# A change to a kernel

A Trainium2 kernel in raw Bass. Each change is traced through the code before it is run; then its result is given, and at the end why.

## The inputs

From the reference program:

~~~python
D_MODEL = 1024
BATCH = 1
SEQ = 256
DEPTH = 2
HEAD_DIM = 64
ROPE_THETA = 10000.0
RMS_EPS = 1e-6
QBLK = 128
NEG_INF = -1e30
GRID_W = 64
NA_HEADS = 8
NA_ROWS = 8
NA_COLS = 16
NA_WIDTH = NA_HEADS * HEAD_DIM
MLA_HEADS = 8
MLA_Q_RANK = 256
MLA_KV_RANK = 128
MLA_NOPE = 64
MLA_ROPE = 32
MLA_V = 64
DIL_PAIRS = ((128, 1), (512, 4), (2048, 16))
DIL_GROUPS = len(DIL_PAIRS)
DIL_HEADS = D_MODEL // HEAD_DIM
D_FF = 4 * D_MODEL
N_EVEN = (DEPTH + 1) // 2
N_ODD = DEPTH // 2
EVEN_IN = 3 * NA_WIDTH + MLA_Q_RANK + MLA_KV_RANK + MLA_ROPE
EVEN_MIX = NA_WIDTH + MLA_HEADS * MLA_V
ODD_IN = DIL_GROUPS * 3 * DIL_HEADS * HEAD_DIM
ODD_MIX = DIL_HEADS * HEAD_DIM
N_A = DEPTH // 2
N_B = DEPTH - N_A
MEM_LEN = 256
MEM_HEADS = 4
MEM_HEAD_DIM = D_MODEL // 8
MEM_WIDTH = MEM_HEADS * MEM_HEAD_DIM
CONV_DIM = D_MODEL
CONV_WIDTH = 3
FOX_HEADS = 8
FOX_HEAD_DIM = D_MODEL // FOX_HEADS
FOX_WIDTH = FOX_HEADS * FOX_HEAD_DIM
D_FF_2 = ((8 * D_MODEL // 3 + 255) // 256) * 256
def setup_inputs(seed=0):
    out = dict(first_inputs(seed))
    for name, value in second_inputs(seed + 1).items():
        if name != "x":
            out[name + "_2"] = value
    return out
def setup_inputs(seed=0):
    import zlib
    import numpy as np
    out = dict(_drawn_inputs(seed))
    spreads = {}
    factors = {'ev_q_norm': 3.533,
     'ffn_norm_2': 3.611,
     'mem_norm_2': 8.0,
     'kv_norm_2': 8.0,
     'final_norm_2': 2.714}
    for name, (base, spread) in spreads.items():
        noise = np.random.default_rng([zlib.crc32(name.encode()), seed]).standard_normal(out[name].shape)
        drawn = base * np.exp(spread * noise) if base else spread * noise
        out[name] = __import__('jax').numpy.asarray(drawn.astype(out[name].dtype))
    for name, factor in factors.items():
        out[name] = (out[name] * factor).astype(out[name].dtype)
    return out
~~~

## The kernel

This version passes the check below. Parts that the changes do not touch are left out, as marked.

~~~python
from contextlib import ExitStack
import numpy as np
import concourse.bass as bass
from concourse import mybir
F32 = mybir.dt.float32
F32R = mybir.dt.float32r
ALU = mybir.AluOpType
ACT = mybir.ActivationFunctionType
AXIS = mybir.AxisListType
P = 128
S = 256
TT = S // P
# ... lines 13 to 44 left out
NGAIN = _at
# ... lines 46 to 151 left out
def build_program(nc, a, out):
# ... lines 153 to 170 left out
    with ctx:
        def sb(name, shape, dt=F32):
            return ctx.enter_context(nc.sbuf_tensor(name, shape, dt))
        def sem(name):
            return ctx.enter_context(nc.semaphore(name))
# ... lines 176 to 181 left out
        X = sb("X", [P, TT, D])
        K = sb("K", [P, NCONST])
        G = sb("G", [P, NGAIN])
# ... lines 185 to 189 left out
        U = sb("U", [P, 23040])
        PS = ctx.enter_context(nc.psum_tensor("PS", [P, 8, 512], F32))
# ... lines 192 to 196 left out
        def region(at, n):
            return U[:, at:at + n]
        H0 = 0
        XS = region(0, 2 * D).rearrange("p (t n) -> p t n", t=TT)
        R = dict(na_qk=2048, na_v=4096, mla_qn=5120, mla_kn=6656, latent=8192, lat_s=9024,
                 c=9792, mla_v=10560, mla_qT=11584, mla_kT=13632, na_bias=15680,
                 sm=18752, pt=20800, kpe=22848)
        MEM = region(16384, 2 * D).rearrange("p (t n) -> p t n", t=TT)
        MEM_S = region(18432, 2 * D).rearrange("p (t n) -> p t n", t=TT)
# ... lines 206 to 213 left out
        FBIAS = P + S
# ... lines 215 to 266 left out
        s_soft = sem("s_soft")
        s_exp = sem("s_exp")
        s_norm = sem("s_norm")
        s_pt = sem("s_pt")
        s_pte = sem("s_pte")
# ... lines 272 to 279 left out
        def head(what, h):
            if what == "na":
                pb = 64 * (h % 2)
                q = region(R["na_qk"] + (h // 2) * S, S)[pb:pb + 64, :]
                k = region(R["na_qk"] + (4 + h // 2) * S, S)[pb:pb + 64, :]
                v = lambda g, kt: region(R["na_v"] + kt * 512 + h * 64, 64)
                y = H0 + (h // 2) * S
                return dict(G=1, q=[q], k=[k], v=v, y_at=y, pb=pb, scale=64 ** -0.5, masked=1.0, bias="na", R=R, h=h)
            if what == "mla":
                pb = 64 * (h % 2)
                q = region(R["mla_qT"] + h * S, S)[0:96, :]
                k = region(R["mla_kT"] + h * S, S)[0:96, :]
                v = lambda g, kt: region(R["mla_v"] + kt * 512 + h * 64, 64)
                y = H0 + (4 + h // 2) * S
                return dict(G=1, q=[q], k=[k], v=v, y_at=y, pb=pb, scale=96 ** -0.5, bias=None, R=R, h=h)
            if what == "dil":
# ... lines 296 to 301 left out
                return dict(G=3, q=q, k=k, v=v, y_at=y, pb=pb, scale=64 ** -0.5, masked=64 ** -0.5, bias="dil", R=RD, h=h)
            if what == "fox":
# ... lines 304 to 307 left out
                return dict(G=1, q=[q], k=[k], v=v, y_at=y, pb=0, scale=1.0, masked=1.0, bias="fox", R=RB, h=h)
# ... lines 309 to 313 left out
            return dict(G=1, q=[q], k=[k], v=v, y_at=y, pb=0, scale=1.0 if l else P ** -0.5, bias=None, R=RB, h=h)
        heads, units, n_groups = [], [], 0
# ... lines 316 to 318 left out
        for st in stages:
            st["h0"] = h_count
            if st["kind"] == "attend":
                st["a0"] = len(heads)
                st["paired"] = st["name"] in ("even", "dilated")
                st["size"] = 2 if st["paired"] else 1
                st["u0"] = len(units)
                st["units"] = range(len(units), len(units) + len(st["what"]) // st["size"])
                units += [range(len(heads) + i, len(heads) + i + st["size"])
                          for i in range(0, len(st["what"]), st["size"])]
                late = (st["u"] - 1) % 2
                st["free"], st["taken"] = 2 - 2 * late, 2 * late
                for what, h in st["what"]:
                    e = head(what, h)
                    e["i"], e["free"], e["taken"] = len(heads) - st["a0"], st["free"], st["taken"]
                    e["distinct"] = st["name"] == "memory0"
                    e["unit"] = next(u for u in st["units"] if len(heads) in units[u])
                    e["slot"] = len(heads) - units[e["unit"]][0]
                    e["paired"] = st["paired"]
                    e["parts"] = 2 if e["G"] == 3 else 1
                    e["w"] = 2 * S if e["G"] == 3 else S
                    used = DIL_W if e["G"] == 3 else S
                    e["cols"] = ([slice(0, P), slice(P, P + S)] if what == "fox" else
                                 [slice(t * e["w"], t * e["w"] + used) for t in range(TT)])
                    if e["parts"] == 2:
                        first = n_groups - 2 * e["slot"]
                        e["group"] = [first + e["slot"] + 1, first + e["slot"] + 3]
                    else:
                        e["group"] = [n_groups + 1]
                    n_groups += e["parts"]
                    heads.append(e)
                h_count += len(st["what"])
            elif st["kind"] == "up" and st["dest"] == "h":
                h_count += st["n"]
            elif st["kind"] == "glu":
                h_count += st["n"] // 2
            elif st["kind"] == "mla_turn":
                h_count += 3
            elif st["kind"] in ("norm", "mem_scale", "final"):
                st["i"] = n_norm - st.get("again", False)
                if not st.get("again") and st.get("t") != 0:
                    n_norm += 2 if st.get("twice") else 1
            if st["kind"] == "norm":
                n_rows += st["rows"]
                n_factors += 2 * bool(st["factor"])
# ... lines 364 to 366 left out
            if st["kind"] == "conv" or st.get("post") == "copy":
                n_sums += st["n"]
            st["x0"] = x_count
            if st["kind"] in ("down", "final") or st.get("twice"):
                x_count += 4
        stages[0]["led"] = stages[0]["raised"] = False
        for st, after in zip(stages, stages[1:]):
            st["lone"] = st["kind"] == "norm" and not st["fill"]
            after["led"] = st["lone"]
            after["raised"] = (st["kind"] == "norm" and st["rows"] and not st["twice"]
                               and st is not stages[0]) or st["kind"] == "fill" or after.get("latents", False)
        last_score, last_pt = {}, {}
        for n, e in enumerate(heads):
            u, i = e["unit"], e["slot"]
            free, taken = e["free"], e["taken"]
            e["o_bank"] = taken if e["G"] == 3 else taken + u % 2
            e["score_banks"] = ((4 + 2 * i, 5 + 2 * i) if e["G"] == 3 else
                                (4 + 2 * (u % 2) + i,) if e["paired"] else
                                (4 + e["i"] if e["distinct"] else 4 + e["i"] % 3,))
            e["score_prev"] = [last_score[b] for b in e["score_banks"] if b in last_score]
            for b in e["score_banks"]:
                last_score[b] = n
            banks = (((free, taken + 1), (free + 1, free))[i] if e["G"] == 3 else
                     (free + i if e["paired"] else free + e["i"] % 2,))
            e["pt_prev"], e["pt"] = [], []
            for g, b in enumerate(banks):
                e["pt_prev"].append(last_pt.get(b))
                last_pt[b] = e["group"][g]
                if e["G"] == 3 and (i, g) == (1, 1):
                    e["pt_prev"][g] = heads[n - 1]["group"][0]
                e["pt"].append(PS[:, b, 0:(2 - g) * S])
            b = e["score_banks"]
            e["scores"] = PS[:, b[0]:b[-1] + 1, :].rearrange("p b n -> p (b n)")
            width = e["w"] * TT
            at = e["R"]["sm"]
            if e["G"] == 3:
                e["probs"] = region(at + i * width, width) if u % 2 == 0 else T[:, i * width:(i + 1) * width]
                e["ptile"] = [region(e["R"]["pt"] + (2 * i + g) * 512, (2 - g) * S) for g in range(2)]
                e["pt_free"] = u
            elif e["paired"]:
                e["probs"] = region(at + (2 * (u % 2) + i) * width, width)
                e["ptile"] = [region(e["R"]["pt"] + (2 * (u % 2) + i) * 512, 512)]
                e["pt_free"] = u - 1
            else:
                e["probs"] = region(at + (e["i"] % 3) * width, width) if e["i"] % 3 < 2 else T1
                e["ptile"] = [region(e["R"]["pt"] + (n % 2) * 512, 512)]
                e["pt_free"] = u - 1
            back = n - 2 * 2 if e["paired"] else n - 3
            e["probs_back"] = back if back >= 0 and heads[back]["paired"] == e["paired"] else None
            if e["probs_back"] is None and n >= 4:
                e["probs_back"] = n - 3
            r = 8 + 8 * (n % 4 if e["paired"] else n % 3)
            e["mx"], e["z"], e["rz"] = ST[:, r:r + 2], ST[:, r + 2:r + 4], ST[:, r + 4:r + 6]
        k_norm = k_turn = n_glu = n_staged = n_cross = 0
        for n, st in enumerate(stages):
            if st["kind"] in ("norm", "mem_turn"):
                st["turn"] = k_turn
                k_turn += st.get("blocks") != (0, 1)
# ... lines 425 to 428 left out
            if st["kind"] in ("up", "glu", "conv") or (st.get("fill") or {}).get("what") == "k":
# ... lines 430 to 433 left out
            if st["kind"] == "down":
# ... lines 435 to 440 left out
                st["each"] = before["kind"] == "glu" or before.get("dest") == "h"
# ... lines 442 to 445 left out
        def e_out_done(n):
            for st in stages:
                if st["kind"] == "attend" and st["a0"] <= n < st["a0"] + len(st["what"]):
                    return st["h0"] + n - st["a0"] + 1
        def raw_count(g, slot):
            if isinstance(g, int):
                return 16 * (g // 2 + 1)
            return g * 8 + (16 if slot == 0 else 8)
        def down_src(st, j):
            if st["src"] == "c":
                at = R["c"] + (0 if st["name"] == "uq" else 2 * S)
# ... lines 457 to 459 left out
        tokens_in = lambda st, x: x.rearrange("p (j r) -> p r j", r=RES) if st.get("by_residue") else x
        tokens_out = lambda st, x: x.rearrange("p (r j) -> p r j", r=RES) if st.get("by_residue") else x
        halves = lambda h: slice(h * (CH // 2), (h + 1) * (CH // 2))
        starts = lambda i, s=0: isinstance(i, int) and i == 0 and s == 0
        def after_first(engine, n, body, first=1):
            for i in range(first):
                body(i)
            repeat(engine, n - first, lambda i: body(i + first))
# ... lines 468 to 471 left out
        def _(sp):
            for t in range(TT):
                sp.dma_start(X[:, t, :], a["x"][0, t * P:(t + 1) * P, :]).then_inc(x_in[t], 16)
            def load(g, slot, src, ks, n):
# ... lines 476 to 479 left out
                dst = W_raw[:, slot, 0:ks * n].rearrange("p (k n) -> p k n", k=ks)
                sp.dma_start(dst, src).then_inc(raw_full[slot], 16)
# ... lines 482 to 545 left out
        def _(pe):
# ... lines 547 to 637 left out
            def down_half(st, j, t, last_half):
                down_chunk(st, st["g"] + j, st["staged0"] + j + 1, (st["g"] + j) % 2, j == 0,
                           j == st["n"] - 1, (t,), last_half)
            def turn_rows(x, b):
                for k in (2 * b, 2 * b + 1):
                    for t in range(TT):
                        at = (k % 2) * S + t * P
                        last = tr(PS[:, 4 + b, at:at + P], x[:, t, k * P:(k + 1) * P], ident)
# ... lines 646 to 654 left out
            def spread(st):
                pe.wait_ge(n_rstd, 2 * st["norm"]["i"] + (4 if st["norm"]["twice"] else 2))
                pe.wait_ge(n_lo, xn_ready + 4)
                for t in range(TT):
                    last = mm(PS[:, 4, t * P:(t + 1) * P], rstd_of(t).to_broadcast([P, P]), ident,
# ... lines 660 to 662 left out
            def scores(u):
                both = [heads[n] for n in units[u]]
                for e in both:
                    for prev in e["score_prev"]:
                        if heads[prev]["bias"]:
                            pe.wait_ge(s_soft, prev + 1)
                        else:
                            pe.wait_ge(s_exp, 2 * prev + 2)
                for t in range(TT):
                    for e in both:
                        at = e["cols"][t].start
                        n = min(S, e["cols"][t].stop - at)
                        last = mm(e["scores"][:, at:at + n], e["q"][0][:, t * P:(t + 1) * P],
                                  e["k"][0][:, 0:n], start=True, stop=True)
                for t, g, half in [x for x in runs if x[1] < both[0]["G"]]:
                    rows, own = slice(half * RUN, (half + 1) * RUN), t * P + half * RUN
                    for e in both:
                        at = e["cols"][t].start + S + ((g - 1) ^ half) * RUN
                        last = mm(e["scores"][rows, at:at + RUN], e["q"][g][:, own:own + RUN],
                                  e["k"][g][:, own:own + RUN], start=True, stop=True)
                last.then_inc(s_score, 1)
            def transposes(n, parts=None):
                e = heads[n]
                pe.wait_ge(s_norm, n + 1)
                for part in range(e["parts"]) if parts is None else parts:
                    if e["pt_prev"][part]:
                        pe.wait_ge(s_pte, e["pt_prev"][part])
                    for i in range(2 - part):
                        for t in range(TT):
                            at = e["cols"][t].start + part * S + i * P
                            if at >= e["cols"][t].stop:
                                continue
                            last = tr(e["pt"][part][:, i * S + t * P:i * S + (t + 1) * P],
                                      e["probs"][:, at:at + P], ident)
                    last.then_inc(s_pt, 1)
            def values(u):
                both = [heads[n] for n in units[u]]
                back = 1 if both[0]["G"] == 3 else 2
                if u >= back:
                    pe.wait_ge(h_done, e_out_done(units[u - back][-1]))
                for e in both:
                    d = (64 if e["paired"] else P)
                    e["o"] = PS[e["pb"]:e["pb"] + d, e["o_bank"], 0:S]
                pe.wait_ge(s_pte, both[-1]["group"][0])
                for kt in range(TT):
                    for e in both:
                        skip = P if kt and e["bias"] == "fox" else 0
                        last = mm(e["o"][:, skip:], e["v"](0, kt),
                                  e["ptile"][0][:, kt * S + skip:(kt + 1) * S],
                                  start=kt == 0, stop=kt == TT - 1 and e["parts"] == 1)
                if both[0]["parts"] == 2:
                    pe.wait_ge(s_pte, both[-1]["group"][1])
                    for t in range(TT):
                        for half in range(2):
                            own = slice(t * P + half * RUN, t * P + (half + 1) * RUN)
                            for e in both:
                                last = mm(e["o"][:, own], e["v"](1 + half, t), e["ptile"][1][:, own],
                                          start=False, stop=t == TT - 1 and half == 1)
                last.then_inc(s_pv, 1)
            def open_attention(st):
# ... lines 723 to 727 left out
                for u in st["units"][:opened(st)]:
                    scores(u)
            def turn_sums():
                pe.wait_ge(f_sum, 1)
                for q in range(TT):
                    last = mm(PS[:, 4, q * 8:q * 8 + 8], f_cum[:, q * P:(q + 1) * P], ident[0:8, 0:8],
# ... lines 734 to 739 left out
            def turn_heads(src, bank, hs):
                for h in hs:
                    for t in range(TT):
                        at = (h % 2) * S + t * P
                        last = tr(PS[0:96, bank + h // 2, at:at + P],
                                  region(src + t * 768 + h * 96, 96), ident)
                last.then_inc(mla_t, 1)
            pe.wait_ge(warm, 1)
            def idle_work(n):
                for _ in range(n):
                    mm(PS[:, 0, :], T[:, 0:P], T[:, 0:512], start=True, stop=True)
# ... lines 751 to 753 left out
            for st in stages:
# ... lines 755 to 775 left out
                elif kind in ("up", "glu"):
                    def body(i, ss=(0, 1)):
                        for s in ss:
# ... lines 779 to 784 left out
                            up_chunk(g0 + 2 * i + s, u0 + 2 * i + s, slots[s], pairs[s],
                                     first=s == 0 and (starts(i) or not st["raised"]),
# ... lines 787 to 846 left out
                elif kind == "down":
                    if st["hosted"]:
                        early = {"memory0": 2, "fox": 2}.get(st["after_attend"]["name"], 1)
                        if early == 2:
                            down_half(st, 1, 1, True)
# ... lines 852 to 870 left out
                elif kind == "mla_turn":
                    pe.wait_ge(mla_p, 1)
                    pe.wait_ge(r_kept, 1)
                    lat = region(R["lat_s"], 768)
                    for b in range(3):
                        for t in range(TT):
                            last = tr(PS[:, 4 + b // 2, (b % 2) * S + t * P:(b % 2) * S + (t + 1) * P],
                                      lat[:, t * 384 + b * P:t * 384 + (b + 1) * P], ident)
                    last.then_inc(mla_t, 1)
                elif kind == "mla_k":
                    pe.wait_ge(mla_p, 2)
                    for b in range(2):
                        acc_free(u0 + b)
                        turn_heads(R["mla_kn"], 2 * pairs[b] - 2 * b, range(4 * b, 4 * b + 4))
                elif kind == "attend":
                    a0, m = st["a0"], len(st["what"])
                    us, then = st["units"], st["next_down"]
                    def accumulators_read():
                        pe.wait_ge(acc_read, u0)
                        if st["paired"]:
                            pe.wait_ge(v_kept, st["v_kept"])
                    if st["name"] == "even":
                        for u in us:
                            for n_ in units[u]:
                                transposes(n_)
                            if u + 2 in us:
                                scores(u + 2)
                            if u == us[0]:
                                accumulators_read()
                            if u >= us[-2]:
# ... lines 901 to 920 stand in the diff
                        down_half(then, 0, 0, False)
                        accumulators_read()
                        scores(us[2])
                        scores(us[3])
                        values(us[0])
                        values(us[1])
                        down_half(then, 1, 0, False)
                        transposes(a0 + 2)
                        transposes(a0 + 3)
                        down_half(then, 0, 1, True)
                        values(us[2])
                        values(us[3])
                    else:
                        transposes(a0)
                        scores(us[3])
                        for u in us:
                            if u + 1 in us:
                                transposes(units[u + 1][0])
                            if u + 4 in us:
                                scores(u + 4)
                            if u == us[0]:
                                accumulators_read()
                            if u == us[-4]:
                                pe.wait_ge(s_soft, units[us[-2]][0] + 1)
                                down_half(then, 0, 0, False)
                            if u == us[-3]:
                                down_half(then, 1, 0, False)
                            if u == us[-2]:
                                down_half(then, 0, 1, True)
                            values(u)
        @block.scalar
        def _(act):
            A = nc.scalar.activation
            def split_hi(g, slot, hs=(0, 1)):
                if not isinstance(g, int) or g >= 2:
                    act.wait_ge(chunk_done, g - 1)
                act.wait_ge(raw_full[slot], raw_count(g, slot))
                for h in hs:
                    A(W_hi[:, slot, halves(h)], W_raw[:, slot, halves(h)],
                      ACT.Copy).then_inc(w_hi, 1)
            def ahead(g, slot):
                if not isinstance(g, int) or g + 1 < G_TOTAL:
                    split_hi(g + 1, 1 - slot)
            def cross(g, u, pair, times=1.0):
# ... lines 965 to 967 left out
                A(T0[:, pair, :].rearrange("p (f t) -> p f t", f=2),
                  PS[:, 2 * pair:2 * pair + 2, S:2 * S], ACT.Copy, scale=times).then_inc(cross_out, 1)
            def square(st, t, again=0):
# ... lines 971 to 974 left out
                src, junk = (MEM, MEM_S) if st["kind"] == "mem_scale" else (X, XS)
                for b in range(2):
# ... lines 977 to 981 left out
                    A(junk[:, t, n], src[:, t, n], ACT.Square, scale=D ** -0.5,
                      accum_out=ST[:, 2 * t + b:2 * t + b + 1]).then_inc(n_sq, 1)
            def keep_rows(st):
                act.wait_ge(r_rows, st["n_rows"])
                A(RR[:], PS[:, 4, 0:S], ACT.Copy, scale=st["norm"]["times"]).then_inc(r_kept, 1)
            def round_xs(st, dst, bank, blocks):
                for b in blocks:
                    act.wait_ge(n_tr, 4 * st["turn"] + b + 1)
                    for k in (2 * b, 2 * b + 1):
                        last = A(tokens_out(st, dst[:, k, 0, :]),
                                 tokens_in(st, PS[:, bank + b, (k % 2) * S:(k % 2 + 1) * S]),
                                 ACT.Copy, scale=G[:, st["gain"] + k:st["gain"] + k + 1])
# ... lines 994 to 997 left out
            def stage_hi(st, j, g, slot, early=False):
                if st["src"] == "c":
# ... lines 1000 to 1002 left out
                elif st.get("hosted"):
# ... lines 1004 to 1011 left out
                if not early or st["src"] == "c":
                    act.wait_ge(chunk_done, g - 1)
                A(SX[:, slot, 0, 0:st["ks"] * S], down_src(st, j), ACT.Copy).then_inc(st_hi, 1)
            def exps(n):
                e = heads[n]
                act.wait_ge(s_soft, n + 1)
                for t in range(TT):
                    src = e["probs"] if e["bias"] else e["scores"]
                    A(e["probs"][:, e["cols"][t]], src[:, e["cols"][t]], ACT.Exp,
                      bias=e["mx"][:, t:t + 1], scale=-1.0 if e["bias"] else e["scale"],
                      accum_out=e["z"][:, t:t + 1]).then_inc(s_exp, 1)
            def keep_pt(n, parts=None):
                e = heads[n]
                for g in range(e["parts"]) if parts is None else parts:
                    act.wait_ge(s_pt, e["group"][g])
                    if e["pt_free"] > 0:
                        act.wait_ge(s_pv, e["pt_free"])
                    A(e["ptile"][g], e["pt"][g], ACT.Copy).then_inc(s_pte, 1)
            act.dma_start(K[:, 0:FIRST], a["const"][:, 0:FIRST]).then_inc(first_in, 16)
            act.dma_start(G[:], a["gains"]).then_inc(first_in, 16)
            act.wait_ge(warm, 1)
            A(ST[:, 60:61], T[:, 0:1], ACT.Square)
            act.wait_ge(first_in, 32)
            for st in stages:
                g0, u0, n, kind = st["g"], st["u"], st["n"], st["kind"]
                slots, pairs = (g0 % 2, (g0 + 1) % 2), (u0 % 2, (u0 + 1) % 2)
                if kind == "final":
                    for t in range(TT):
                        square(st, t)
                elif kind == "norm":
                    if g0 and not st["again"]:
                        square(st, 0)
                    if st["fill"]:
                        ahead(g0, slots[0])
# ... lines 1046 to 1072 left out
                elif kind in ("up", "conv", "natural"):
                    def body(i, ss=(0, 1)):
                        for s in ss:
                            if st.get("dest") == "na_v" and s == 1:
                                act.wait_ge(mla_t, 4)
                                A(region(R["mla_qT"], 2048)[0:96, :],
                                  PS[0:96, 4:8, :].rearrange("p b n -> p (b n)"),
                                  ACT.Copy).then_inc(mla_a, 1)
# ... lines 1081 to 1084 left out
                            if kind == "up" and s == 1 and st.get("next_attend"):
                                if st["next_attend"]["name"] == "memory0":
                                    stage_early(st["next_attend"]["next_down"])
                                exps(st["next_attend"]["a0"])
                                exps(st["next_attend"]["a0"] + 1)
                            if kind != "natural":
                                cross(g0 + 2 * i + s, u0 + 2 * i + s, pairs[s], st.get("times", 1.0))
                    early = st.get("next_down")
# ... lines 1093 to 1106 left out
                elif kind == "glu":
                    def body(i):
                        for s in range(2):
                            if not (st["led"] and starts(i, s)):
                                ahead(g0 + 2 * i + s, slots[s])
                            if s == 0 and sums_in(st, i):
                                act.wait_ge(f_a, 2)
                                A(f_abs, f_abs, ACT.Ln, bias=1.0).then_inc(f_a, 1)
                            if st.get("sums") and isinstance(i, int) and i + s == 1:
                                A(ST[:, 60 + i:61 + i], G[:, 0:1], ACT.Silu)
                            if s == 1:
# ... lines 1118 to 1121 left out
                                A(T3, T1, ACT.Silu).then_inc(silu_out, 1)
                            cross(g0 + 2 * i + s, u0 + 2 * i + s, pairs[s])
                    if st.get("sums"):
                        act.wait_ge(f_v, 1)
                        A(f_abs, f_abs, ACT.Exp, scale=-1.0).then_inc(f_a, 1)
# ... lines 1127 to 1131 left out
                elif kind == "dilated_in":
                    def keep(i, b):
                        act.wait_ge(rope_tr, 4 * i + b + 1)
                        at = i * DIL_SIZE + (DIL0 + (b // 2) * 2048 + (b % 2) * 1024)
                        A(U[:, bass.ds(at, 1024)],
                          PS[:, 4 + 2 * (b % 2):6 + 2 * (b % 2), :].rearrange("p b n -> p (b n)"),
                          ACT.Copy).then_inc(rope_kept, 1)
# ... lines 1139 to 1160 left out
                elif kind == "forget":
                    ahead(g0, slots[0])
                    act.wait_ge(chunk_done, g0 + 1)
                    A(f_cum, PS[0:8, 2 * pairs[0], S:2 * S], ACT.Copy).then_inc(f_a, 1)
                elif kind == "mla_in":
                    act.wait_ge(acc_read, st["u"])
                    lat = region(R["latent"], 832)
                    for t in range(TT):
                        A(T1[:, t * 256:(t + 1) * 256], lat[:, t * 416:t * 416 + 256], ACT.Square,
                          accum_out=ST[:, 4 + t:5 + t])
                        last = A(T2[:, t * 256:t * 256 + P], lat[:, t * 416 + 256:t * 416 + 384],
# ... lines 1172 to 1175 left out
                elif kind == "attend":
                    a0, m = st["a0"], len(st["what"])
                    us, then = st["units"], st["next_down"]
                    def keep_unit(u):
                        for n_ in units[u]:
                            keep_pt(n_)
                    def exps_unit(u):
                        for n_ in units[u] if u in us else ():
                            exps(n_)
                    if st["name"] == "even":
                        exps_unit(us[0])
                        act.wait_ge(chunk_done, g0)
                        A(region(R["na_v"] + 512, 512), PS[:, st["taken"] + 1, :], ACT.Copy,
                          scale=rstd_of(1)).then_inc(v_kept, 1)
                        keep_unit(us[0])
                        exps_unit(us[1])
                        exps_unit(us[2])
                        for u in us[1:]:
                            keep_unit(u)
                            exps_unit(u + 2)
                            if u == us[-4]:
                                stage_early(then)
                            if u == us[-2]:
                                ahead(then["g"], then["g"] % 2)
                    elif st["name"] == "dilated":
                        exps_unit(us[0])
                        act.wait_ge(chunk_done, g0)
                        for half in range(2):
                            rows = slice(half * RUN, (half + 1) * RUN)
                            to = slice((1 - half) * RUN, (2 - half) * RUN)
                            A(region(DIL0 + (1 + half) * DIL_SIZE + 4096 + 1024 + 512, 512)[to, :],
# ... lines 1207 to 1216 stand in the diff
                                ahead(then["g"], then["g"] % 2)
                    elif st["name"] == "memory0":
                        keep_unit(us[0])
                        keep_unit(us[1])
                        ahead(then["g"], then["g"] % 2)
                        exps_unit(us[2])
                        exps_unit(us[3])
                        keep_unit(us[2])
                        keep_unit(us[3])
                    else:
                        for u in us:
                            keep_unit(u)
                            exps_unit(u + 2)
                            if u == us[-5]:
                                stage_early(then)
                            if u == us[-4]:
                                ahead(then["g"], then["g"] % 2)
        @block.vector
        def _(dve):
# ... lines 1236 to 1241 left out
            def split_lo(g, slot, hs=(0, 1)):
                for h in hs:
                    dve.wait_ge(w_hi, 2 * g + h + 1)
                    V.tensor_tensor(W_lo[:, slot, halves(h)], W_raw[:, slot, halves(h)],
                                    W_hi[:, slot, halves(h)], ALU.subtract).then_inc(w_lo, 1)
            def ahead(g, slot):
                if not isinstance(g, int) or g + 1 < G_TOTAL:
                    split_lo(g + 1, 1 - slot)
            def add_halves(st, dst, u, pair):
                dve.wait_ge(cross_out, u - st["u"] + st["cross0"] + 1)
                if st.get("times"):
                    return V.scalar_tensor_tensor(dst.rearrange("p (f t) -> p f t", f=2),
                                                  PS[:, 2 * pair:2 * pair + 2, 0:S], st["times"],
                                                  T0[:, pair, :].rearrange("p (f t) -> p f t", f=2),
                                                  ALU.mult, ALU.add)
                return V.tensor_tensor(dst.rearrange("p (f t) -> p f t", f=2),
                                       PS[:, 2 * pair:2 * pair + 2, 0:S],
                                       T0[:, pair, :].rearrange("p (f t) -> p f t", f=2), ALU.add)
            def by_rows(dst, n):
                dve.wait_ge(up_sum, n)
                v = dst.rearrange("p (f t) -> p f t", f=2)
                return V.tensor_tensor(v, v, RR[:].unsqueeze(1).to_broadcast([P, 2, S]), ALU.mult)
            def rest_xs(st, dst, bank, b):
                dve.wait_ge(n_hi, 4 * st["turn"] + b + 1)
                for k in (2 * b, 2 * b + 1):
                    last = V.scalar_tensor_tensor(
                        tokens_out(st, dst[:, k, 1, :]),
                        tokens_in(st, PS[:, bank, (k % 2) * S:(k % 2 + 1) * S]),
                        G[:, st["gain"] + k:st["gain"] + k + 1], tokens_out(st, dst[:, k, 0, :]),
                        ALU.mult, ALU.subtract)
                return last
            def soft(n):
                e = heads[n]
                dve.wait_ge(s_score, e["unit"] + 1)
                if e["probs_back"] is not None:
                    back = heads[e["probs_back"]]
                    dve.wait_ge(s_pt, back["group"][-1])
                sc = e["scores"].rearrange("p (t n) -> p t n", t=2)
                if e["bias"] is None and e["scale"] == 1.0:
                    V.tensor_reduce(e["mx"], sc, AXIS.X, ALU.max, negate=True).then_inc(s_soft, 1)
                    return
                if e["bias"] is None:
                    link(V.tensor_reduce(e["mx"], sc, AXIS.X, ALU.max, negate=True))
                    V.tensor_scalar(e["mx"], e["mx"], e["scale"], None,
                                    ALU.mult).then_inc(s_soft, 1)
# ... lines 1287 to 1300 left out
                last.then_inc(s_soft, 1)
            def normalise(n):
                e = heads[n]
                dve.wait_ge(s_exp, 2 * n + 2)
                link(V.reciprocal(e["rz"], e["z"]))
                for t in range(TT):
                    pr = e["probs"][:, e["cols"][t]]
                    last = V.tensor_scalar(pr, pr, e["rz"][:, t:t + 1], None, ALU.mult)
                last.then_inc(s_norm, 1)
            def output(u):
# ... lines 1311 to 1317 left out
                V.tensor_copy(y, o).then_inc(h_done, len(units[u]))
# ... lines 1319 to 1348 left out
            def fox_mask(part):
                dve.wait_ge(ck_in, 32)
                for t, hs in (((0, range(6)), (0, range(6, 8))), ((1, range(3)),), ((1, range(3, 6)),),
                              ((1, range(6, 8)),))[part]:
                    n_keys = P * (t + 1)
                    dst = region(fox_bias_at[hs[0]], len(hs) * FBIAS).rearrange(
# ... lines 1355 to 1375 left out
            for st in stages:
# ... lines 1377 to 1390 left out
                elif kind in ("norm", "fill"):
# ... lines 1392 to 1408 left out
                    if st.get("fill"):
# ... lines 1410 to 1414 left out
                        else:
                            dve.wait_ge(chunk_done, g0 + 1)
                            dst = region(at, 1024).rearrange("p (t n) -> p t n", t=2)
# ... lines 1418 to 1423 left out
                elif kind == "up":
# ... lines 1425 to 1427 left out
                    def body(i, ss=(0, 1)):
                        for s in ss:
# ... lines 1430 to 1437 left out
                            dst = U[:, bass.ds(at + c * 512, 512)]
                            if st["post"] == "copy":
                                add_halves(st, dst, u0 + c, pairs[s]).then_inc(up_sum, 1)
                                if starts(i, s):
                                    dve.wait_ge(r_kept, rows_at)
                                by_rows(dst, st["sum0"] + c + 1).then_inc(acc_read, 1)
# ... lines 1444 to 1455 left out
                elif kind == "glu":
                    def body(i):
# ... lines 1458 to 1480 left out
                        if sums_in(st, i):
                            dve.wait_ge(f_turn, 1)
                            V.tensor_copy(ST[:, 32:48], PS[:, 4, 0:16]).then_inc(f_col, 1)
# ... lines 1484 to 1569 left out
                elif kind == "conv":
                    for c in range(4):
                        for part in range(3):
# ... lines 1573 to 1579 left out
                            dst = (conv_b[:, c % 2, :], T1, T2)[part]
                            add_halves(st, dst, u0 + j, (u0 + j) % 2).then_inc(up_sum, 1)
# ... lines 1582 to 1584 left out
                            by_rows(dst, st["sum0"] + j + 1).then_inc(acc_read, 1)
                elif kind == "down":
# ... lines 1587 to 1599 left out
                    for t in range(TT):
# ... lines 1601 to 1623 left out
                        else:
# ... lines 1625 to 1627 left out
                            V.tensor_copy(region(R["mla_v"] + t * 512, 512)
                                          .rearrange("p (h d) -> p h d", h=8),
                                          yh[:, :, 64:128]).then_inc(x_new, 2)
                    if st["after"] == "q":
                        dve.wait_ge(x_new, st["x0"] + 4)
                        for t in range(TT):
                            q = region(R["mla_qn"] + t * 768, 768).rearrange("p (h d) -> p h d", h=8)
                            rope32(q[:, :, 64:96], q[:, :, 64:96], t, 8, t == TT - 1)
                    if st["after"] == "kv":
                        for t in range(TT):
                            kn = region(R["mla_kn"] + t * 768, 768).rearrange("p (h d) -> p h d", h=8)
# ... lines 1639 to 1641 left out
                elif kind == "mla_turn":
                    dve.wait_ge(mla_t, 1)
                    for b in range(3):
                        col = GAINS["q_norm"] + b if b < 2 else GAINS["ckv_norm"]
                        V.tensor_scalar(region(R["c"] + b * S, S),
                                        PS[:, 4 + b // 2, (b % 2) * S:(b % 2 + 1) * S],
                                        G[:, col:col + 1], None, ALU.mult).then_inc(h_done, 1)
                elif kind == "mla_k":
                    window_bias(range(0, 4))
                    for b in range(2):
                        dve.wait_ge(mla_t, 2 + b)
                        V.tensor_copy(region(R["mla_kT"] + b * 1024, 1024)[0:96, :],
                                      PS[0:96, 2 * pairs[b]:2 * pairs[b] + 2, :]
                                      .rearrange("p b n -> p (b n)")).then_inc(acc_read, 1)
                    window_bias(range(4, 8))
                elif kind == "forget":
# ... lines 1658 to 1660 left out
                    V.tensor_tensor(f_z, PS[0:8, 2 * pairs[0], 0:S], f_cum, ALU.add).then_inc(acc_read, 1)
                    dve.wait_ge(acc_read, u0 + 1)
                    link(V.tensor_tensor(f_z, f_z, RR[0:8, :], ALU.mult))
                    link(V.tensor_scalar(f_z, f_z, G[0:8, GAINS["b_f"]:GAINS["b_f"] + 1], None, ALU.add))
                    V.tensor_scalar(f_min, f_z, 0.0, None, ALU.min)
                    V.scalar_tensor_tensor(f_abs, f_z, -1.0, f_z, ALU.mult, ALU.max).then_inc(f_v, 1)
                elif kind == "attend":
                    a0, m = st["a0"], len(st["what"])
                    us, then = st["units"], st["next_down"]
                    def normalise_unit(u):
                        for n_ in units[u]:
                            normalise(n_)
                    def soft_unit(u):
                        for n_ in units[u] if u in us else ():
                            soft(n_)
                    def second_chunk():
                        ahead(then["g"], then["g"] % 2)
                    if st["name"] == "even":
                        soft_unit(us[1])
                        for u in us:
                            if u + 1 in us:
                                normalise_unit(u + 1)
                            if u > us[0]:
                                output(u - 1)
                            soft_unit(u + 2)
                        second_chunk()
# ... lines 1687 to 1696 stand in the diff
                        second_chunk()
                        dve.wait_ge(conv_cu_done, 4)
                        soft_unit(us[2])
                        soft_unit(us[3])
                        output(us[0])
                        output(us[1])
                        normalise_unit(us[2])
                        normalise_unit(us[3])
                        output(us[2])
                        output(us[3])
                    else:
                        soft_unit(us[2])
                        soft_unit(us[3])
                        for u in us:
                            if u > us[0] and u + 1 in us:
                                normalise_unit(u + 1)
                            if u + 1 == us[-2]:
                                second_chunk()
                            if u > us[0]:
                                soft_unit(u + 3)
# ... lines 1717 to 1719 left out
        def _(pool):
# ... lines 1721 to 1734 left out
            nc.gpsimd.tensor_tensor(G[:, both], G[:, both], G[:, GAINS["final"]:GAINS["final"] + KD],
                                    ALU.mult)
            for st in stages:
# ... lines 1738 to 1774 left out
                if kind == "down":
                    def body(i, js=(0, 1)):
                        for s in js:
                            j, slot = 2 * i + s, (g0 + s) % 2
# ... lines 1779 to 1796 left out
                elif st.get("sums"):
# ... lines 1798 to 1804 left out
                    for h in range(8):
                        for t in range(TT):
                            dst = region(fox_bias_at[h] + t * P, P * (t + 1))
# ... lines 1808 to 1810 left out
                elif kind == "conv":
# ... lines 1812 to 1817 left out
                    then = next(x for x in stages if x["name"] == "a_out")
                    for c in range(4):
                        if c == 3:
                            for j in range(2):
                                slot = (then["g"] + j) % 2
                                pool.wait_ge(st_hi, then["staged0"] + j + 1)
# ... lines 1824 to 1829 left out
                        for tap in (2, 1, 0):
                            dst = conv_acc if tap == 2 else conv_tap
# ... lines 1832 to 1917 left out
~~~

## The check

Each version is built for the chip and then run in the instruction-level simulator with its race detector on. The run must end, and the outputs must be finite and agree with the reference within bounds. A version can fail by a data race, a semaphore race, a deadlock, NaN or inf, wrong values, a read of memory that it has not written, or a refusal by the build. The simulator fills memory that was never written with NaN and refuses most reads of bytes that still belong to an earlier tile.

## Change 1, to the kernel above

~~~diff
--- before.py
+++ after.py
@@ -901,20 +901,22 @@
                                 down_half(then, 0, u % 2, u == us[-1])
                             values(u)
                     elif st["name"] == "dilated":
+                        scores(us[1])
                         for u in us:
-                            if u + 1 in us:
-                                scores(u + 1)
-                            else:
-                                pe.wait_ge(s_soft, a0 + m)
-                                down_half(then, 0, 0, False)
                             for part in range(2):
                                 if part and u == us[0]:
                                     accumulators_read()
                                 for n_ in units[u]:
                                     transposes(n_, (part,))
-                            if u == us[-1]:
-                                down_half(then, 0, 1, True)
-                            values(u)
+                            if u > us[0]:
+                                values(u - 1)
+                            if u + 2 in us:
+                                scores(u + 2)
+                            else:
+                                if u == us[-2]:
+                                    pe.wait_ge(s_soft, a0 + m)
+                                down_half(then, 0, u - us[-2], u == us[-1])
+                        values(us[-1])
                     elif st["name"] == "memory0":
                         transposes(a0)
                         transposes(a0 + 1)
@@ -1207,10 +1209,10 @@
                               PS[rows, st["taken"] + 1, :], ACT.Copy,
                               scale=rope_rstd(1)[rows, :]).then_inc(v_kept, 1)
                         for u in us:
+                            exps_unit(u + 1)
                             for part in range(2):
                                 for n_ in units[u]:
                                     keep_pt(n_, (part,))
-                            exps_unit(u + 1)
                             if u == us[-3]:
                                 stage_early(then)
                             if u == us[-2]:
@@ -1687,10 +1689,13 @@
                         output(us[-1])
                     elif st["name"] == "dilated":
                         for u in us:
+                            soft_unit(u + 1)
+                            if u + 1 in us:
+                                normalise(units[u + 1][0])
                             if u > us[0]:
-                                normalise_unit(u)
                                 output(u - 1)
-                            soft_unit(u + 1)
+                            if u + 1 in us:
+                                normalise(units[u + 1][1])
                         second_chunk()
                         output(us[-1])
                     elif st["name"] == "memory0":
~~~

### Trace

1. The diff, hunk by hunk.
 - PE, dilated: `scores(us[1])` moves ahead of the loop. `values` lags one unit, `scores(u + 2)` follows it, and the two `down_half` calls move to the last two trips. Touched: score banks 4 to 7, pt banks, bank `taken`, and `s_score`, `s_pt`, `s_pte`, `s_pv`, `s_soft`.
 - ACT, dilated: `exps_unit(u + 1)` goes before the `keep_pt` calls. Touched: `s_soft`, `s_exp`, `s_pt`, `s_pv`, `s_pte`, the probs and ptile regions.
 - DVE, dilated: `soft_unit(u + 1)` comes first, then normalise of slot 0, `output(u - 1)`, and normalise of slot 1, all for unit u+1. Touched: `s_score`, `s_soft`, `s_exp`, `s_norm`, `s_pv`, `h_done`.

2. Static facts. `DIL_HEADS` = 1024 // 64 = 16, and `size` is 2, giving 8 units; name them U to U+7 in the global numbering. With N groups counted before unit U, slot 0 gets `group` = [N+1, N+3]. Slot 1 starts with n_groups = N+2, so `first` = N and `group` = [N+2, N+4]. Unit U+1 has slot 0 [N+5, N+7] and slot 1 [N+6, N+8]. Both engines walk part 0 of both slots, then part 1 of both, so the numbering matches the new loops as well.

3. PSUM banks for pt. `banks = (((free, taken + 1), (free + 1, free))[i]`. Slot 0 uses `free` for part 0 and `taken + 1` for part 1. Slot 1 uses `free + 1` for part 0 and `free` again for part 1. Slot 1's part 1 therefore reuses the bank of slot 0's part 0 within the same unit. The code guards it with `e["pt_prev"][g] = heads[n - 1]["group"][0]`, meaning that in unit U+1 the wait is `s_pte` >= N+5.

4. Does the early scores call stall? `scores(us[1])` waits `s_soft` for both heads of U, because `bias` is "dil". The old loop also needed the softmax work of U done before its first trip: its DVE loop has no soft or normalise for `us[0]`. Those calls lie in left-out lines. Nothing in the moved PE call demands more than `s_soft` of U, which precedes normalisation of U. No circle is visible here.

5. DVE trip U. `soft_unit(U+1)` waits `s_score` >= U+2, supplied by the early scores. Its probs are in T, since units alternate between the sm region and T. It then normalises slot 0 of U+1, waiting `s_exp`. ACT now runs `exps_unit(U+1)` at the top of its trip U, with `s_soft` supplied by the soft just issued. Both normalisations of U+1 can complete, so the reordering of those two engines is coherent in this trip.

6. PE trip U. Part 0 of both slots is transposed. `accumulators_read()` waits `acc_read` and `v_kept`, and ACT raises `v_kept` before its loop. Part 1 of slot 1 waits `s_pte` >= N+1. ACT's `keep_pt` for slot 0, part 0 waits `s_pt` >= N+1 and then `s_pv` >= `pt_free` = U, which the units of earlier stages supply. It copies, and `s_pte` becomes N+1. The trip finishes its transposes. `u > us[0]` is false, so no values call is issued. `scores(U+2)` waits `s_soft` of U+1, met by step 5. ACT completes all four copies, leaving `s_pte` = N+4 and `s_pv` = U.

7. ACT and DVE enter trip U+1. DVE `soft_unit(U+2)` waits `s_score` >= U+3, raised in step 6, and waits `s_pt` >= N+4 for the sm probs, also done. ACT `exps_unit(U+2)` follows, and DVE normalises slot 0 of U+2. DVE then calls `output(U)`. Its wait is in left-out lines, but the result of `values(U)` does not exist until PE issues it.

8. PE trip U+1, part 0. `transposes` waits `s_norm`, met by step 5. Slot 0's `pt_prev` is N+4 (bank `free`, last used by slot 1, part 1 of U), and slot 1's is N+2. Both are met, so `s_pt` reaches N+6.

9. PE trip U+1, part 1. Slot 0 waits `s_pte` >= N+3, met, and `s_pt` becomes N+7. Slot 1 waits `pe.wait_ge(s_pte, e["pt_prev"][part])` with N+5. Who raises `s_pte` from N+4 to N+5? Only ACT's `keep_pt` for slot 0, part 0 of U+1. That call runs `act.wait_ge(s_pt, e["group"][g])` with N+5, which passes, then `act.wait_ge(s_pv, e["pt_free"])`.

10. The value of `pt_free` there: the G == 3 branch sets `e["pt_free"] = u`, here U+1. It must be so strict because `ptile` is `region(e["R"]["pt"] + (2 * i + g) * 512, ...)`, with no dependence on u, so every unit shares the same four tiles. `s_pv` rises by one at the end of each `values`, so U+1 requires `values(U)` finished. In the new PE code `values(u - 1)` = `values(U)` stands after both parts of `transposes` in trip U+1.

11. The circle: PE waits at slot 1, part 1 of U+1 for `s_pte` = N+5. ACT waits at slot 0, part 0 of U+1 for `s_pv` = U+1. Only the PE instruction behind the blocked wait can raise it. PE's LDWEIGHTS pull-ahead cannot help, because the Trainium skill's TensorE page says MATMULs start and complete in program order, and the wait sits ahead of them. In the old loop `values(U)` ended trip U, before the transposes of U+1, and this edge was open.

12. Could another increment rescue it? The printed `s_pv` increment is in `values` alone, and an extra one would also break the global unit count that `pt_free` and the other stages rely on. `s_pte` is raised only in `keep_pt`, on a strict FIFO engine whose next entry is the blocked one.

13. Remaining places. `down_half(then, 0, u - us[-2], ...)` gives t = 0 then 1, with `last_half` true on the final trip, as before. Its `s_soft` >= a0 + m wait still precedes the first half. The last trips are not reached. The score-bank rewrites keep their `score_prev` waits, and the sm/T probs reuse keeps its `s_pt` wait.

14. Weighing. The accesses reached before the stall carry waits in the printed lines, so no race is shown ahead of it. The circular wait depends on no timing and is met in the second dilated trip, on every schedule. The forecast is that PE and ACT stop for ever, with DVE behind them at `output(U)`.

Verdict before the run: it deadlocks (chance of passing: 2 in 100).

### Result

The version deadlocked.

~~~text
DeadlockException: Deadlock detected!
simulate(): machine quiescent with 10 timeline(s) still parked — deadlock:
  Core 0: ACT waits for PE, PE waits for ACT.
  The program has branches, so an instruction said to be still to come may never run.
  Core 0: ACT is stuck at I-8558 (Activation, kernel.py:1031): s_pv (Sem154) is 8 and must be >= 9. PE I-3525 (Matmult, kernel.py:719) would add 1, but comes 14 instructions after I-3509, where PE is stuck; 23 more instructions would add to it.
  Core 0: PE is stuck at I-3509 (Matmult, kernel.py:695): s_pte (Sem153) is 20 and must be >= 21. ACT I-8558 (Activation, kernel.py:1031) would add 1, but ACT is stuck at it; 43 more instructions would add to it.
  Core 0: SP is stuck at I-13328 (FusedRegOps, just before kernel.py:481): w_lo (Sem111) is 166 and must be >= 168. DVE I-11204 (TensorTensor, kernel.py:1247) would add 1, but comes 97 instructions after I-11094, where DVE is stuck; 195 more instructions would add to it.
  Core 0: PL is stuck at I-13531 (FusedRegOps, just before kernel.py:1785): st_hi (Sem117) is 22 and must be >= 23. ACT I-8641 (Activation, kernel.py:1016) would add 1, but comes 55 instructions after I-8558, where ACT is stuck; 39 more instructions would add to it.
  Core 0: DVE is stuck at I-11094 (EventSemaphore, just before kernel.py:1320): s_pv (Sem154) is 8 and must be >
~~~

## Trying a fix

Step 11 of the trace found this circle. With U = 8 and N = 16, ACT needs `s_pv` >= 9 but sees 8, and PE needs `s_pte` >= 21 but sees 20. `values(u - 1)` must issue after part 0 and before part 1.

~~~diff
--- before.py
+++ after.py
@@ -907,8 +907,8 @@
                                 if part and u == us[0]:
                                     accumulators_read()
+                                elif part:
+                                    values(u - 1)
                                 for n_ in units[u]:
                                     transposes(n_, (part,))
-                            if u > us[0]:
-                                values(u - 1)
                             if u + 2 in us:
                                 scores(u + 2)
~~~

`values(u - 1)` needs only the previous unit's `s_pte` and `output(u - 2)`, both reachable, and raises `s_pv` before slot 1's part 1 waits. Bank `taken` is apart from the transpose banks, and each unit still gets one `values`, so counts hold. The remaining risk is `stage_early`, whose left-out waits could want an output that now comes later, and left-out uses of `T`. Both seem unlikely. Chance of passing: 88 in 100.

The patched version passed the check.

The run confirms that moving `values(u - 1)` cures the circle, though the patched version was not run on a chip. The lag of one unit stays; part 1's transposes now queue behind those matmuls. "must issue after part 0" is false: any place in the trip ahead of slot 1's part 1 wait opens the circle, even before part 0. The forecast guessed at left-out lines for `stage_early` and `T`. The ACT and DVE hunks were not tested alone.

## Why change 1 failed

The rule comes from the code: an in-order engine cannot meet a wait through its own later instruction. In the original kernel the same bank reuse and the same `pt_free` were harmless, because `values(u)` ended each trip, ahead of the next unit's transposes. A chip would hang on the same circle; the Trainium skill's page on hangs names unsatisfiable semaphore waits as a cause.

The trace in hindsight. Steps 9 to 11 decided it, and they hold. Step 1 says "all for unit u+1" of the DVE calls, which is false of `output(u - 1)`; nothing later rests on that. Step 4 rested on left-out lines for the softmax and normalisation of the first unit, and step 7 for the wait in `output`. The result settles both doubts as far as this stall: PE and ACT got to the second unit, and DVE is parked on `s_pv`. The last dilated trips, which the failing version did not reach, ran to the end in the patched version, so the waits and the `down_half` order that step 13 read there stand.

To carry over. When work on an in-order engine is moved behind a wait, follow the chain that must meet that wait through the other engines: no link of it may need an increment from the moved work. Here the wait was for the evacuation of a PSUM bank reused within one unit, and that evacuation needed the `values` call now issued after the reuse.
